# A change to a kernel

A Trainium2 kernel in raw Bass. Each change is traced through the code before it is run; then its result is given, and at the end why.

## The inputs

From the reference program:

~~~python
D_MODEL = 2048
BATCH = 1
SEQ = 256
DEPTH = 1
HEAD_DIM = 128
ROPE_THETA = 10000.0
NORM_EPS = 1e-6
Q_BLOCK = 128
NEG_INF = -1e30
TINY = 1e-30
NSA_HEADS = 8
NSA_KV_GROUPS = 2
NSA_HPG = NSA_HEADS // NSA_KV_GROUPS
CMP_BLOCK = 32
CMP_STRIDE = 16
CMP_HIDDEN = 256
SEL_BLOCK = 64
SEL_TOPK = 16
SEL_Q_CHUNK = 32
FORCED_SCORE = 1e4
WINDOW = 512
FOX_HEADS = 8
PEER_HEADS = 8
PEER_N_KEYS = 128
PEER_N_EXPERTS = PEER_N_KEYS * PEER_N_KEYS
PEER_KEY_DIM = 256
PEER_HALF = PEER_KEY_DIM // 2
PEER_TOPK = 16
PEER_TOKEN_CHUNK = 128
NSA_Q_W = NSA_HEADS * HEAD_DIM
NSA_KV_W = NSA_KV_GROUPS * HEAD_DIM
NSA_GATE_W = 3 * NSA_HEADS
FOX_W = FOX_HEADS * HEAD_DIM
IN_WIDTHS = (NSA_Q_W, NSA_KV_W, NSA_KV_W, NSA_KV_W, NSA_KV_W, NSA_KV_W, NSA_KV_W, NSA_GATE_W, FOX_W, FOX_W, FOX_W, FOX_HEADS, D_MODEL, D_MODEL)
IN_TOTAL = sum(IN_WIDTHS)
kernel_name = 'nsa_fox_peer_hybrid_block'
_drawn_inputs = setup_inputs
def setup_inputs(seed: int = 0) -> dict:
    key = jax.random.key(seed)
    ks = jax.random.split(key, 24)
    f32 = jnp.float32
    def nrm(k, shape, scale):
        return jax.random.normal(k, shape, f32) * scale
    return {
        'x': nrm(ks[0], (BATCH, SEQ, D_MODEL), 1.0),
        'norm_mix_gain': 1.0 + nrm(ks[1], (DEPTH, D_MODEL), 0.05),
        'w_in': nrm(ks[2], (DEPTH, D_MODEL, IN_TOTAL), D_MODEL ** -0.5),
        'nsa_gate_bias': nrm(ks[3], (DEPTH, NSA_GATE_W), 0.1),
        'fox_forget_bias': 3.0 + nrm(ks[4], (DEPTH, FOX_HEADS), 0.5),
        'merge_gate_bias': nrm(ks[5], (DEPTH, 2 * D_MODEL), 0.1),
        'k_cmp_pos': nrm(ks[6], (DEPTH, CMP_BLOCK, HEAD_DIM), 0.1),
        'k_cmp_w1': nrm(ks[7], (DEPTH, CMP_BLOCK * HEAD_DIM, CMP_HIDDEN), (CMP_BLOCK * HEAD_DIM) ** -0.5),
        'k_cmp_w2': nrm(ks[8], (DEPTH, CMP_HIDDEN, HEAD_DIM), CMP_HIDDEN ** -0.5),
        'v_cmp_pos': nrm(ks[9], (DEPTH, CMP_BLOCK, HEAD_DIM), 0.1),
        'v_cmp_w1': nrm(ks[10], (DEPTH, CMP_BLOCK * HEAD_DIM, CMP_HIDDEN), (CMP_BLOCK * HEAD_DIM) ** -0.5),
        'v_cmp_w2': nrm(ks[11], (DEPTH, CMP_HIDDEN, HEAD_DIM), CMP_HIDDEN ** -0.5),
        'w_up_nsa': nrm(ks[12], (DEPTH, NSA_Q_W, D_MODEL), NSA_Q_W ** -0.5),
        'w_up_fox': nrm(ks[13], (DEPTH, FOX_W, D_MODEL), FOX_W ** -0.5),
        'w_out': nrm(ks[14], (DEPTH, D_MODEL, D_MODEL), D_MODEL ** -0.5),
        'norm_ffn_gain': 1.0 + nrm(ks[15], (DEPTH, D_MODEL), 0.05),
        'peer_w_query': nrm(ks[16], (DEPTH, D_MODEL, PEER_HEADS * PEER_KEY_DIM), D_MODEL ** -0.5),
        'peer_sub_keys_1': nrm(ks[17], (DEPTH, PEER_HEADS, PEER_N_KEYS, PEER_HALF), PEER_HALF ** -0.5),
        'peer_sub_keys_2': nrm(ks[18], (DEPTH, PEER_HEADS, PEER_N_KEYS, PEER_HALF), PEER_HALF ** -0.5),
        'peer_expert_down': nrm(ks[19], (DEPTH, PEER_N_EXPERTS, D_MODEL), D_MODEL ** -0.5),
        'peer_expert_up': nrm(ks[20], (DEPTH, PEER_N_EXPERTS, D_MODEL), 0.5),
        'norm_final_gain': 1.0 + nrm(ks[21], (D_MODEL,), 0.05),
    }
def setup_inputs(seed=0):
    import zlib
    import numpy as np
    out = dict(_drawn_inputs(seed))
    spreads = {}
    factors = {'nsa_gate_bias': 2.92, 'k_cmp_pos': 4.273}
    for name, (base, spread) in spreads.items():
        noise = np.random.default_rng([zlib.crc32(name.encode()), seed]).standard_normal(out[name].shape)
        drawn = base * np.exp(spread * noise) if base else spread * noise
        out[name] = jnp.asarray(drawn.astype(out[name].dtype))
    for name, factor in factors.items():
        out[name] = (out[name] * factor).astype(out[name].dtype)
    return out
~~~

## The kernel

This version passes the check below. Parts that the changes do not touch are left out, as marked.

~~~python
from contextlib import ExitStack
import numpy as np
import concourse.bass as bass
from concourse import mybir
F32 = mybir.dt.float32
F32R = mybir.dt.float32r
U32 = mybir.dt.uint32
ALU = mybir.AluOpType
ACT = mybir.ActivationFunctionType
AX_X = mybir.AxisListType.X
P = 128
SEQ = 256
D = 2048
HALVES = SEQ // P
HD = 128
ROT = HD // 2
KC = D // P
NSA_H, GROUPS, HPG = 8, 2, 4
# ... lines 19 to 24 stand in the diff
TINY = 1e-30
GELU_C0, GELU_C1 = 0.7978845608028654, 0.044715
PEER_H, NKEYS, TOPK = 8, 128, 16
SLOTS = PEER_H * TOPK
LOWEST = -3.0e38
Q_N, KV_C, KV_S, KV_W, G_N = 0, 1024, 1536, 2048, 2560
Q_F, V_F, F_F, G_A = 2584, 4632, 5656, 5664
NGATE = 3 * NSA_H
CT = {}
def _columns():
# ... lines 35 to 41 stand in the diff
NCONST = _columns()
def const_table():
    t = np.zeros((P, NCONST + NKEYS), np.float32)
    t[:, NCONST:] = np.arange(NKEYS)
    def put(name, a):
        lo, hi = CT[name]
        t[:a.shape[0], lo:hi] = a.reshape(a.shape[0], -1)
    i = np.arange(P)
    put("ident", np.eye(P, dtype=np.float32))
    put("tri", (i[:, None] <= i[None, :]).astype(np.float32))
    causal = np.where(i[None, :] <= i[:, None], 0.0, NEG)
    put("mask", np.concatenate([causal, np.zeros((P, P)), causal], axis=1))
    freq = np.float32(10000.0) ** (-np.arange(0, HD, 2, dtype=np.float32) / np.float32(HD))
    ang = np.arange(SEQ, dtype=np.float32)[:, None] * freq[None, :]
    put("cos", np.cos(ang).reshape(HALVES, P, ROT).transpose(1, 0, 2))
    put("sin", np.sin(ang).reshape(HALVES, P, ROT).transpose(1, 0, 2))
    end = np.arange(NCMP) * CMP_STRIDE + CMP_BLOCK - 1
    angc = end.astype(np.float32)[:, None] * freq[None, :]
    put("cosc", np.cos(angc))
    put("sinc", np.sin(angc))
    seen = (end[None, None, :] <= (i[:, None, None] + P * np.arange(HALVES)[None, :, None]))
    put("c01", seen.astype(np.float32))
    put("cneg", np.where(seen, 0.0, NEG))
    put("iota", np.tile(np.arange(TOPK), (P, 1)))
    sel = np.zeros((2 * FOX_H, FOX_H))
# ... lines 67 to 72 stand in the diff
GATES0, UPS0, OUT0, QRY0, NBLK = 11, 19, 23, 27, 31
CMP_AFTER = 4
W_IN_COL = [Q_N, Q_N + 512, KV_C, KV_S, KV_W, Q_F, Q_F + 512, Q_F + 1024, Q_F + 1536, V_F, V_F + 512]
TRANSPOSED = {2, 5, 6, 7, 8}
UNITS = [("fox", h) for h in range(FOX_H)] + [(b, h) for h in range(NSA_H) for b in ("sel", "win")]
# ... lines 78 to 80 left out
GS = 8
# ... lines 82 to 86 left out
NG = (DENSE[0] + DENSE[1]) // GS
SPREAD_G = 20
# ... lines 89 to 93 left out
def build(nc, x, norm_mix_gain, w_in, nsa_gate_bias, fox_forget_bias, merge_gate_bias, k_cmp_pos, k_cmp_w1,
          k_cmp_w2, v_cmp_pos, v_cmp_w1, v_cmp_w2, w_up_nsa, w_up_fox, w_out, norm_ffn_gain, peer_w_query,
          peer_sub_keys_1, peer_sub_keys_2, peer_expert_down, peer_expert_up, norm_final_gain, consts, out):
    with ExitStack() as ctx:
        def sem(name):
            return ctx.enter_context(nc.semaphore(name))
        base = -(-nc.sbuf_base // 512) * 512
        def at(name, shape, kb, dt=F32):
            n = int(np.prod(shape[1:])) * 4
            assert base + kb * 1024 + n <= nc.sbuf_usable_end, name
            return nc.alloc_sbuf_tensor_at(name, shape, dt, offset=int(base + kb * 1024))
# ... lines 105 to 107 left out
        ones = at("ones", [P, P], 6)
# ... lines 109 to 111 left out
        def tile(*dims, dt=F32, parts=P):
            n = int(np.prod(dims))
            a = small[0:parts, cut[0]:cut[0] + n]
            cut[0] += n
            assert cut[0] <= 896
            if len(dims) > 1:
                names = "abcd"[:len(dims)]
                a = a.rearrange(f"p ({' '.join(names)}) -> p {' '.join(names)}", **dict(zip(names, dims)))
            return a if dt == F32 else a.bitcast(dt)
        def const(name, parts=P):
            lo, hi = CT[name]
            return ct[0:parts, lo:hi]
        ident = const("ident")
        act_hi = at("act_hi", [P, KC, SEQ], 10, F32R)
        act_lo = at("act_lo", [P, KC, SEQ], 26, F32R)
        raw = at("raw", [P, PIECES, KPP, 512], 42)
        w_hi = at("w_hi", [P, 2, KPP, 512], 74, F32R)
# ... lines 129 to 139 left out
        kswT = at("kswT", [P, 2, GROUPS, SEQ], 154)
        kvcT = at("kvcT", [P, 2, GROUPS, SEQ], 158)
        pcT = at("pcT", [NCMP, 2, SEQ], 158)
        xres = at("xres", [P, HALVES, D], 138)
        o_hi = at("o_hi", [P, 16, SEQ], 162, F32R)
# ... lines 145 to 151 stand in the diff
        prob = at("prob", [P, P_RING, 384], 194)
        pT = at("pT", [P, 2, 384], 200)
        gf_raw = at("gf_raw", [P, KC, 32], 194)
# ... lines 155 to 157 left out
        abT = at("abT", [2 * FOX_H, 2, SEQ], 203)
        w2 = at("w2", [P, 2, 2, HD], 205)
# ... lines 160 to 200 left out
        bias32 = tile(32)
# ... lines 202 to 205 left out
        ez = tile(HALVES, FOX_H)
        lz = tile(HALVES, FOX_H)
        lf = tile(HALVES, FOX_H)
        tg = tile(HALVES, NGATE)
        gate = tile(HALVES, NGATE)
        ab = tile(2, HALVES, 2 * FOX_H)
        kcT = tile(GROUPS, NCMP)
        negmax = tile(NU, 2)
        psums = tile(NU, 2)
        prec = tile(NU, 2)
        pscale = tile(NU, 2)
        cmx, csum, crec = tile(16), tile(16), tile(16)
# ... lines 218 to 223 stand in the diff
        hidT = at("hidT", [P, 2, 2, GROUPS * NCMP], 202)
        cp = at("cp", [P, 4, HALVES, NSA_H, NCMP], 138)
        psum = ctx.enter_context(nc.psum_tensor("psum", [P, 8, 512], F32))
        x_loaded = [sem(f"x_loaded{half}") for half in range(HALVES)]
        setup_loaded = sem("setup_loaded")
        late_loaded = sem("late_loaded")
        raw_loaded = [sem(f"raw_loaded{p}") for p in range(PIECES)]
# ... lines 231 to 237 left out
        const_done = sem("const_done")
# ... lines 239 to 257 left out
        cum_ps = sem("cum_ps")
        ab_done = sem("ab_done")
        ab_ps = sem("ab_ps")
# ... lines 261 to 266 stand in the diff
        hidT_ps = sem("hidT_ps")
        hidT_done = sem("hidT_done")
        kvc_ps = sem("kvc_ps")
# ... lines 270 to 282 left out
        hi_done = sem("hi_done")
        lo_done = sem("lo_done")
        piece_used = sem("piece_used")
# ... lines 286 to 318 left out
        numT_done = sem("numT_done")
# ... lines 320 to 322 left out
        w_ps = sem("w_ps")
        wT_done = sem("wT_done")
# ... lines 325 to 341 left out
        w_in_v = w_in[0].rearrange("(k p) n -> p k n", p=P)
# ... lines 343 to 355 left out
        SCORE_BANKS = ((2, 3, 6, 7), (4, 5, 6, 7))
        def uses(b):
            return b + 1 + 2 * (1 if not isinstance(b, int) or b > CMP_AFTER else 0)
# ... lines 359 to 382 left out
        def _(sp):
            sp.dma_start(x_in[:, 0, :], x_v[:, 0, :]).then_inc(x_loaded[0], 16)
            sp.dma_start(x_in[:, 1, :], x_v[:, 1, :]).then_inc(x_loaded[1], 16)
            for dst, src in ((rows[0:32, 0, :], merge_gate_bias[0].rearrange("(c p) -> c p", p=P)),
# ... lines 387 to 389 left out
                sp.dma_start(dst, src).then_inc(setup_loaded, 16)
            def load(b, src, first=False):
                for p in range(PIECES):
                    if not first:
                        sp.wait_ge(lo_done, 4 * (b - 1) + p + 1)
                    sp.dma_start(raw[:, p], src(p)).then_inc(raw_loaded[p], 16)
            def w_in_piece(col):
                return lambda p: w_in_v[:, KPP * p:KPP * p + KPP, col]
            for b in range(GATES0):
                col = W_IN_COL[b]
                if b == CMP_AFTER + 1:
                    for kv, w1 in enumerate((k_cmp_w1, v_cmp_w1)):
                        w1_v = w1[0].rearrange("(r d) h -> d r h", d=HD)
                        for p in range(PIECES):
# ... lines 404 to 407 left out
                            sp.dma_start(raw[:, p].rearrange("p k n -> p (k n)").rearrange("p (r h) -> p r h", h=CMP_HID),
                                         w1_v[:, 8 * p:8 * p + 8, :]).then_inc(raw_loaded[p], 16)
                    for p in range(PIECES):
                        sp.wait_ge(cmp_used, PIECES + p + 1)
                        sp.dma_start(raw[:, p], w_in_piece(slice(col, col + 512))(p)).then_inc(raw_loaded[p], 16)
# ... lines 413 to 438 left out
            sp.dma_start(final_row[:], norm_final_gain.unsqueeze(0).partition_broadcast(P)).then_inc(row_loaded, 16)
# ... lines 440 to 442 left out
                    sp.dma_start(out_v[:, half, cs], xn[:, half, cs]).then_inc(stored, 16)
            sp.wait_ge(stored, 2 * 16 * HALVES)
        @block.tensor
# ... lines 446 to 451 stand in the diff
            def transpose_x(src, n0, chunks):
                for k in chunks:
# ... lines 454 to 457 left out
                    for half in range(HALVES):
                        ins = nc.tensor.transpose(psum[:, X_BANKS[n0 > 0][k % 4], half * P:(half + 1) * P],
                                                  src[:, half, k * P:(k + 1) * P], ident)
                    ins.then_inc(xT_ps, 1)
            def nat_piece(hi, lo, p, banks, n=512, kpp=KPP, w0=0):
                for k in range(kpp):
                    kk = kpp * p + k
                    for half in range(HALVES):
# ... lines 466 to 469 left out
                        last = mm(o, act_lo[:, kk, t], hi[:, k, :], start=False, stop=kk == KC - 1)
                return last
            def tr_piece(hi, lo, ahi, alo, k0, bank, nk):
                for k in range(KPP):
                    kk = k0 + k
                    for c in range(4):
# ... lines 476 to 480 left out
                        last = mm(o, lo[:, k, cs], ahi[:, kk, :], start=False, stop=kk == nk - 1)
                return last
            def weight_block(b, par, kind, before=None, behind=None):
                bank = (2 if kind in ("nat", "tr") else 4) * par
                for p in range(PIECES):
# ... lines 486 to 491 left out
                    if kind in ("nat", "out"):
                        last = nat_piece(hi, lo, p, [psum[:, bank, :], psum[:, bank + 1, :]])
                    elif kind in ("tr", "qry"):
                        last = tr_piece(hi, lo, act_hi, act_lo, KPP * p, bank, KC)
                    else:
                        fox = p // 2
                        last = tr_piece(hi, lo, o_hi[:, 8 * fox:8 * fox + 8], o_lo[:, 8 * fox:8 * fox + 8],
                                        KPP * (p % 2), bank + 2 * fox, 2 * KPP)
                    last.then_inc(piece_used, 1)
# ... lines 501 to 507 left out
            def after(b):
                if b == 1:
# ... lines 510 to 512 left out
                    for k in range(KC):
                        mm(o, gf_hi[:, k, :], act_hi[:, k, :], start=k == 0, stop=False)
                        mm(o, gf_hi[:, k, :], act_lo[:, k, :], start=False, stop=False)
                        last = mm(o, gf_lo[:, k, :], act_hi[:, k, :], start=False, stop=k == KC - 1)
                    last.then_inc(gf_ps, 1)
                if b == 2:
                    pe.wait_ge(gfT_done, 1)
                    for half in range(HALVES):
                        ins = nc.tensor.transpose(psum[:, 7, half * 32:half * 32 + 32], gfT[:, half * P:(half + 1) * P],
                                                  ident[0:32, 0:32])
                    ins.then_inc(gfz_ps, 1)
                if b == 4:
                    pe.wait_ge(lf_done, 1)
                    tri = const("tri")
                    mm(psum[:, 5, 0:8], tri, lf[:, 0, :], start=True, stop=True)
                    mm(psum[:, 5, 8:16], ones[:], lf[:, 0, :], start=True, stop=False)
                    mm(psum[:, 5, 8:16], tri, lf[:, 1, :], start=False, stop=True).then_inc(cum_ps, 1)
                    pe.wait_ge(flat_done, 1)
                    pe.wait_ge(gz_done, 1)
                    for kv in range(2):
                        for p in range(PIECES):
# ... lines 534 to 544 stand in the diff
                            ins = nc.tensor.transpose(psum[0:16, 4, x_ * SEQ + half * P:x_ * SEQ + (half + 1) * P],
                                                      ab[:, x_, half, :], ident)
                    ins.then_inc(ab_ps, 1)
                if b == 6:
                    pe.wait_ge(gy_done, 1)
                    for kv in range(2):
                        for hc in range(2):
                            c = (2 * kv + hc) * GROUPS * NCMP
                            ins = nc.tensor.transpose(psum[:, 7, c:c + GROUPS * NCMP], hid2[:, kv, hc * P:(hc + 1) * P],
                                                      ident[0:GROUPS * NCMP, 0:GROUPS * NCMP])
                    ins.then_inc(hidT_ps, 1)
                if b == 7:
                    pe.wait_ge(hidT_done, 1)
                    pe.wait_ge(late_loaded, 16 * NLATE)
                    for kv in range(2):
                        for g in range(GROUPS):
                            for hc in range(2):
                                last = mm(psum[0:NCMP, 6, kv * 256 + g * HD:kv * 256 + (g + 1) * HD],
                                          hidT[:, kv, hc, g * NCMP:(g + 1) * NCMP], w2[:, kv, hc, :],
                                          start=hc == 0, stop=hc == 1)
                    last.then_inc(kvc_ps, 1)
# ... lines 566 to 596 left out
                if b == 10:
# ... lines 598 to 600 left out
                    for half in range(HALVES):
                        for h in range(NSA_H):
                            last = mm(psum[:, 7, (half * NSA_H + h) * 16:(half * NSA_H + h) * 16 + NCMP],
                                      qnT[:, h, half * P:(half + 1) * P], kcT[:, h // HPG, :],
                                      start=half == 0 and h == 0, stop=True)
                    last.then_inc(cs_ps, 1)
# ... lines 607 to 613 left out
            def score(u):
# ... lines 615 to 621 left out
                for half in range(HALVES):
                    n = P * (half + 1)
                    o = S[:, P * half:P * half + n]
                    last = mm(o, q[:, half * P:(half + 1) * P], k[:, 0:n], start=True, stop=kind != "fox")
                    if kind == "fox":
                        last = mm(o, aug[:, h, half * P:(half + 1) * P], abT[:, 1, 0:n], start=False, stop=True)
                last.then_inc(score_ps, 1)
# ... lines 629 to 702 left out
            def key_scores(half, pair):
                for j in range(4 * pair, 4 * pair + 4):
                    last = mm(psum[:, SCORE_BANKS[half][pair], (j % 4) * NKEYS:(j % 4 + 1) * NKEYS],
# ... lines 706 to 724 left out
            for pair in range(4):
                last = key_scores(1, pair)
            last.then_inc(ks_ps, 1)
            def numbers_T(half):
                pe.wait_ge(num_done, half + 1)
                if half > 0:
                    pe.wait_ge(numT_done, half)
                for l in range(2):
                    ins = nc.tensor.transpose(psum[:, 0, l * P:(l + 1) * P], key12[:, l, :], ident)
                ins.then_inc(num_ps, 1)
            def weights_T(half):
                pe.wait_ge(w_done, half + 1)
                if half > 0:
# ... lines 738 to 743 stand in the diff
                if not first:
                    pe.wait_ge(W_out, b - 1)
                for q in range(BT):
                    ins = mm(psum[:, 2 + par, q * P:(q + 1) * P], oh[0:DENSE[half], 0, par, q, :],
# ... lines 748 to 753 left out
            for c in range(4):
                last = mm(psum[:, 4 + c, :], ident, xres[:, 0, 512 * c:512 * c + 512], start=True, stop=False)
            last.then_inc(xres_in, 1)
            spread(0, 0, 0, first=True)
            spread(1, 0, 1, first=True)
            with pe.Fori(1, NB // 2) as i:
# ... lines 760 to 768 stand in the diff
                pe.wait_ge(u_lo_done, i + 1)
                pe.wait_ge(c_lo_done, i + 1)
                for half in range(HALVES):
                    hi, lo = c_hi[:, q % 2, 1 - half, :], c_lo[q % 2][:, 1 - half, :]
                    for c in range(4):
                        o, n = psum[:, 4 * (1 - half) + c, :], slice(512 * c, 512 * c + 512)
                        mm(o, hi, u_hi[:, q % 2, n], start=first and half == 1, stop=False)
                        mm(o, hi, u_lo[q][:, n], start=False, stop=False)
                        last = mm(o, lo, u_hi[:, q % 2, n], start=False, stop=end)
                    last.then_inc(half_summed if half == 0 else chunk_used, 1)
# ... lines 779 to 786 left out
        def _(pool):
# ... lines 788 to 791 left out
            def rope(x1, x2, cos, sin, t1, t2, done, count):
                tt = nc.gpsimd.tensor_tensor
                seq(tt(t1, x1, sin, ALU.mult))
                seq(tt(t2, x2, sin, ALU.mult))
                pool.wait_ge(pool_seq, n[0])
                seq(tt(x1, x1, cos, ALU.mult))
                seq(tt(x2, x2, cos, ALU.mult))
                pool.wait_ge(pool_seq, n[0])
                seq(tt(x1, x1, t2, ALU.subtract))
                pool.wait_ge(pool_seq, n[0])
                tt(x2, x2, t1, ALU.add).then_inc(done, 1)
                pool.wait_ge(done, count)
# ... lines 804 to 809 stand in the diff
            rope(qn[:, :, :, 0:ROT], qn[:, :, :, ROT:HD], table("cos", NSA_H), table("sin", NSA_H),
                 rt[:, 0], rt[:, 1], roped, 1)
            pool.wait_ge(actA, 5)
            pool.wait_ge(dveA, 5)
            for sw in range(2):
                rope(kvsw[:, :, sw, 0:GROUPS, 0:ROT], kvsw[:, :, sw, 0:GROUPS, ROT:HD], table("cos", GROUPS),
                     table("sin", GROUPS), rt[:, 0, :, 0:GROUPS], rt[:, 1, :, 0:GROUPS], roped, sw + 2)
            def ctable(name):
                return const(name, NCMP).unsqueeze(1).to_broadcast([NCMP, GROUPS, ROT])
# ... lines 819 to 828 left out
            for t in range(NG * GS):
                half, slot = t // SLOTS, t % SLOTS
                if slot % (2 * TOPK) == 0:
                    pool.wait_ge(eidx_done, t // (2 * TOPK) + 1)
# ... lines 833 to 836 left out
                else:
                    pool.wait_ge(piece_used, 4 * NBLK)
# ... lines 839 to 849 left out
        def _(act):
# ... lines 851 to 858 left out
            def norm_stats(src, junk, i, half):
                seq(A(junk[:, half, :], src[:, half, :], ACT.Square, accum_out=ss[:, i:i + 1]))
# ... lines 861 to 865 left out
                    A(act_hi[:, k, :], psum[:, X_BANKS[n0 > 0][k % 4], 0:SEQ], ACT.Copy,
                      scale=cols[:, gain + k:gain + k + 1]).then_inc(act_hi_done, 1)
            act.wait_ge(const_done, 1)
# ... lines 869 to 893 stand in the diff
                two = bank.rearrange("p (c t) -> p c t", t=SEQ)
                if b < 2:
                    dst = qn[:, 0, 4 * b:4 * b + 4, :].rearrange("p h d -> p (h d)")
                elif b == 2:
                    dst, bank = kvcT[:, 0], two
                elif b < 5:
                    dst = kvsw[:, 0, b - 3].rearrange("p h d -> p (h d)")
                elif b < 9:
                    dst, bank = qkfT[:, 4 * (b - 5):4 * (b - 5) + 2, :], two
                elif b < 11:
                    dst = vf[:, 0, 512 * (b - 9):512 * (b - 9) + 512]
                else:
                    c = b - QRY0
                    dst, bank = qT[:, 4 * c:4 * c + 2, :], psum[:, 4 * (b % 2), :].rearrange("p (c t) -> p c t", t=SEQ)
                nc.scalar.copy(dst, bank).then_inc(actA, 1)
            def hook(b):
                if b == 2:
                    act.wait_ge(gf_ps, 1)
                    nc.scalar.copy(gfT[:], psum[0:32, 7, 0:SEQ]).then_inc(gfT_done, 1)
                if b == 3:
                    act.wait_ge(fx_done, 1)
                    seq(A(ez[:], az[:], ACT.Exp, scale=-1.0))
                    seq(A(tg[:], gz[:, :, 0:NGATE], ACT.Tanh, scale=0.5))
                    act.wait_ge(act_seq, n[0])
# ... lines 918 to 926 stand in the diff
                    A(hid2[:], hid1[:], ACT.Tanh, scale=GELU_C0).then_inc(gelu_tanh, 1)
                if b == 7:
                    act.wait_ge(hidT_ps, 1)
                    nc.scalar.copy(hidT[:].rearrange("p v c n -> p (v c n)"), psum[:, 7, 0:4 * GROUPS * NCMP]).then_inc(hidT_done, 1)
                if b == 8:
                    act.wait_ge(kvc_ps, 1)
                    nc.scalar.copy(kc[:].rearrange("p g d -> p (g d)"), psum[0:NCMP, 6, 0:256]).then_inc(kc_done, 1)
                if b == 9:
                    for f in range(2):
                        act.wait_ge(fill_ps, f + 1)
                        nc.scalar.copy(qnT[:, 2 * f:2 * f + 2, :].rearrange("p h t -> p (h t)"), psum[:, 4 + f, :]).then_inc(fillA, 1)
                if b == 10:
                    act.wait_ge(fill_ps, 5)
                    nc.scalar.copy(kswT[:, 0].rearrange("p g t -> p (g t)"), psum[:, 4, :]).then_inc(fillA, 1)
# ... lines 941 to 947 stand in the diff
                    split_x(0, MIX_G, 1)
                hi_piece(b, 1)
                if b >= 1:
# ... lines 951 to 954 left out
                hi_piece(b, 2)
                if b == 0:
                    split_x(0, MIX_G, 3)
                hi_piece(b, 3)
                if b == 0:
                    act.wait_ge(late_loaded, 16 * NLATE)
                    nc.scalar.copy(gf_hi[:], gf_raw[:]).then_inc(gf_hi_done, 1)
# ... lines 962 to 968 left out
            def pT_out(u):
# ... lines 970 to 972 left out
                nc.scalar.copy(pT[:, u % 2, :], psum[:, 2 + u % 2, 0:384]).then_inc(pT_done, 1)
            def head_hi(hs):
                act.wait_ge(pv_done, last_unit(hs) + 1)
                nc.scalar.copy(o_hi[:, o_place(hs), :], psum[:, 4 + hs % 2, 0:SEQ]).then_inc(o_hi_done, 1)
            done_at = {last_unit(hs) + 3: hs for hs in range(16)}
            hi_piece(GATES0, 0)
            for t in range(NU + 4):
# ... lines 980 to 983 left out
                if t < NU:
                    exp_unit(t)
                    kind, h = UNITS[t]
                    if kind == "sel":
                        act.wait_ge(pcT_ps, h + 1)
                        if h >= 2:
                            act.wait_ge(pv_done, FOX_H + 2 * (h - 2) + 1)
                        nc.scalar.copy(pcT[:, h % 2, :], psum[0:NCMP, 6, 0:SEQ]).then_inc(pcT_done, 1)
# ... lines 992 to 996 left out
            def gate_evac(b, par):
                g = b - GATES0
                for c in range(4):
                    src = psum[:, 2 * par + c // 2, (c % 2) * SEQ:(c % 2 + 1) * SEQ]
                    if isinstance(b, int):
                        dst, bias = gateT[:, 4 * g + c, :], hbias[:, 4 * g + c:4 * g + c + 1]
                    else:
                        dst = gateT[:, bass.ds(g * 4 + c, 1), :].rearrange("p o t -> p (o t)")
# ... lines 1005 to 1013 left out
            def gates_block(b, par):
                def middle():
                    act.wait_ge(piece_used, b * 4)
# ... lines 1017 to 1037 left out
            act.dma_start(ffn_row[:], norm_ffn_gain.partition_broadcast(P)).then_inc(fin_loaded, 16)
# ... lines 1039 to 1051 left out
            for f in range(4):
                act.wait_ge(keyT_ps, f + 1)
                nc.scalar.copy(keysT[:, 4 * f:4 * f + 4, :].rearrange("p j k -> p (j k)"), psum[:, 6 + f % 2, :]).then_inc(keyT_done, 1)
# ... lines 1055 to 1077 left out
            def final_stats(half):
                i = 2 * HALVES + half
                if half == 0:
                    act.wait_ge(half_summed, NKEYS)
                    src = psum[:, 4:8, :].rearrange("p k n -> p (k n)")
                else:
                    act.wait_ge(x2_done, 1)
                    src = xres[:, 1, :]
# ... lines 1086 to 1092 left out
            def numbers_out(half):
                act.wait_ge(num_ps, half + 1)
                nc.scalar.copy(numT[:, half].rearrange("p l t -> p (l t)"), psum[:, 0, 0:2 * P]).then_inc(numT_done, 1)
# ... lines 1096 to 1102 left out
            def weights_out(half):
                act.wait_ge(w_ps, half + 1)
                nc.scalar.copy(wT[0:DENSE[half]], psum[0:DENSE[half], 1, 0:P]).then_inc(wT_done, 1)
# ... lines 1106 to 1129 left out
            def u_high(i):
# ... lines 1131 to 1135 left out
                nc.scalar.copy(u_hi[:, i % 2, :], u_raw[i % 4][:]).then_inc(u_hi_done, 1)
# ... lines 1137 to 1146 left out
            def c_high(i):
                if i >= 2:
                    act.wait_ge(chunk_used, i - 1)
                nc.scalar.copy(c_hi[:, i % 2], W[:, :, i, :]).then_inc(c_hi_done, 1)
# ... lines 1151 to 1175 left out
        def _(dve):
            V = nc.vector
            tt, ts, stt = V.tensor_tensor, V.tensor_scalar, V.scalar_tensor_tensor
            n = [0]
            def seq(ins):
                ins.then_inc(dve_seq, 1)
                n[0] += 1
# ... lines 1183 to 1188 stand in the diff
            def inverse_rms(i0, count):
                dve.wait_ge(squares, count)
                seq(V.reciprocal(rstd[:, i0:i0 + HALVES], rms[:, i0:i0 + HALVES]))
                settle()
            def scale_rows(dst, src, i0, q):
                cs = slice(512 * q, 512 * q + 512)
                for half in range(HALVES):
                    ins = ts(dst[:, half, cs], src[:, half, cs], rstd[:, i0 + half:i0 + half + 1], None, ALU.mult)
# ... lines 1197 to 1210 left out
            def lo_piece(b, p):
                dve.wait_ge(hi_done, b * 4 + (p + 1))
                tt(w_lo[:, p % 2], raw[:, p], f32(w_hi[:, p % 2]), ALU.subtract).then_inc(lo_done, 1)
            def evac(b):
                dve.wait_ge(piece_used, 4 * (b + 1))
                bank = psum[:, bank_of(b) + 1, :]
                two = bank.rearrange("p (c t) -> p c t", t=SEQ)
                if b < 2:
                    dst = qn[:, 1, 4 * b:4 * b + 4, :].rearrange("p h d -> p (h d)")
                elif b == 2:
                    dst, bank = kvcT[:, 1], two
                elif b < 5:
                    dst = kvsw[:, 1, b - 3].rearrange("p h d -> p (h d)")
                elif b < 9:
                    dst, bank = qkfT[:, 4 * (b - 5) + 2:4 * (b - 5) + 4, :], two
                elif b < 11:
                    dst = vf[:, 1, 512 * (b - 9):512 * (b - 9) + 512]
# ... lines 1228 to 1236 left out
                else:
                    c = b - QRY0
                    dst, bank = qT[:, 4 * c + 2:4 * c + 4, :], two
                V.tensor_copy(dst, bank).then_inc(dveA, 1)
            def hook(b):
                if b == 3:
                    dve.wait_ge(gfz_ps, 1)
                    dve.wait_ge(late_loaded, 16 * NLATE)
                    tt(gz[:], psum[:, 7, 0:64].rearrange("p (h c) -> p h c", c=32),
                       bias32.unsqueeze(1).to_broadcast([P, HALVES, 32]), ALU.add).then_inc(gz_done, 1)
                    dve.wait_ge(gz_done, 1)
                    f = gz[:, :, NGATE:32]
                    seq(ts(nz[:], f, -1.0, None, ALU.mult))
                    settle()
                    tt(az[:], f, nz[:], ALU.max).then_inc(fx_done, 1)
                    dve.wait_ge(actA, 3)
                    dve.wait_ge(dveA, 3)
                    for kv, pc0 in ((0, KPOS), (1, VPOS)):
                        tok = kvcT[:, kv].rearrange("p g (n r) -> p r g n", r=CMP_STRIDE)
                        for m in range(2):
# ... lines 1257 to 1263 stand in the diff
                    dve.wait_ge(gt_done, 1)
                    stt(lf[:], gz[:, :, NGATE:32], 0.0, lz[:], ALU.min, ALU.subtract).then_inc(lf_done, 1)
                    seq(ts(gate[:], tg[:], 0.5, 0.5, ALU.mult, ALU.add))
                if b == 5:
                    dve.wait_ge(cum_ps, 1)
                    c_ = psum[:, 5, 0:16].rearrange("p (h c) -> p h c", c=FOX_H)
                    ts(ab[:, 0, :, 0:FOX_H], c_, 1.0 / SCALE, None, ALU.mult)
                    ts(ab[:, 1, :, FOX_H:], c_, -1.0 / SCALE, None, ALU.mult).then_inc(ab_done, 1)
                if b == 6:
                    dve.wait_ge(ga_done, 2)
                    seq(tt(hid1[:], hid[:], hid[:], ALU.mult))
# ... lines 1275 to 1277 left out
                    tt(hid1[:], hid2[:], hid[:], ALU.mult).then_inc(gelu_in, 1)
# ... lines 1279 to 1282 left out
                if b == 8:
                    dve.wait_ge(kc_done, 1)
                    V.tensor_copy(vc.rearrange("p g d -> p (g d)"), psum[0:NCMP, 6, 256:512]).then_inc(vc_done, 1)
                if b == 9:
                    for f in (2, 3):
                        dve.wait_ge(fill_ps, f + 1)
                        V.tensor_copy(qnT[:, 2 * f:2 * f + 2, :].rearrange("p h t -> p (h t)"), psum[:, 4 + f, :]).then_inc(fillD, 1)
                if b == 10:
                    dve.wait_ge(fill_ps, 6)
                    V.tensor_copy(kswT[:, 1].rearrange("p g t -> p (g t)"), psum[:, 5, :]).then_inc(fillD, 1)
            for b in range(GATES0):
# ... lines 1294 to 1310 left out
                if b == 0:
                    dve.wait_ge(gf_hi_done, 1)
                    tt(gf_lo[:], gf_raw[:], f32(gf_hi[:]), ALU.subtract).then_inc(gf_lo_done, 1)
# ... lines 1314 to 1340 left out
            def head_lo(hs):
                dve.wait_ge(o_hi_done, hs + 1)
                o = o_place(hs)
                tt(o_lo[:, o, :], psum[:, 4 + hs % 2, 0:SEQ], f32(o_hi[:, o, :]), ALU.subtract).then_inc(o_lo_done, 1)
# ... lines 1345 to 1349 left out
            def cmp_before_exp():
# ... lines 1351 to 1359 left out
                tt(cp[:, 0], cp[:, 1], over_blocks(cmx), ALU.subtract).then_inc(c2_done, 1)
            def cmp_after_exp():
# ... lines 1362 to 1373 left out
                tt(cp[:, 3], cp[:, 2], over_blocks(crec), ALU.mult).then_inc(pc_done, 1)
# ... lines 1375 to 1394 left out
            def up_out(c):
                b = UPS0 + c
                dve.wait_ge(piece_used, 4 * (b + 1))
                dve.wait_ge(actA, UPS0)
                bank = bank_of(b)
                for x_, o in ((0, up_a), (1, up_b)):
                    ps = psum[:, bank + 2 * x_:bank + 2 * x_ + 2, :].rearrange("p k t -> p (k t)")
                    g = gateT[:, 16 * x_ + 4 * c:16 * x_ + 4 * c + 4, :].rearrange("p k t -> p (k t)")
                    last = stt(o[:].rearrange("p k t -> p (k t)"), g, 1.0, ps, ALU.add, ALU.mult)
                last.then_inc(dveA, 1)
                dve.wait_ge(dveA, b - 7)
                tt(up_a[:], up_a[:], up_b[:], ALU.add).then_inc(up_sum, 1)
# ... lines 1407 to 1435 left out
            def top_lists(half, h):
# ... lines 1437 to 1441 left out
                if h % 2 == 1 and (half == 0 or h == PEER_H - 1):
                    V.sem_inc(topk_read, 1)
# ... lines 1444 to 1450 left out
            def topk_end(half, h0, h1):
# ... lines 1452 to 1455 left out
                tt(g, top[:, half, hs], top[:, half, hs, 0:1].to_broadcast([P, nh, TOPK]), ALU.subtract).then_inc(soft_in, 1)
# ... lines 1457 to 1465 left out
                iota = const("iota").unsqueeze(1).to_broadcast([P, ns, TOPK])
# ... lines 1467 to 1478 left out
                V.tensor_copy(eidx[:, half, ks], eidf[:, ks]).then_inc(eidx_done, 1)
                if h1 == PEER_H:
                    V.sem_inc(num_done, 1)
# ... lines 1482 to 1494 left out
            V.tensor_reduce(ss[:, HALVES:2 * HALVES], ss4[:], AX_X, ALU.add).then_inc(ms_done, 1)
# ... lines 1496 to 1547 left out
            def gelu_inner(half, lo, hi, g1, g2):
# ... lines 1549 to 1553 left out
                tt(g1, g2, a, ALU.mult).then_inc(inner_done, 1)
# ... lines 1555 to 1578 left out
            def u_low(i):
                dve.wait_ge(u_hi_done, i + 1)
                tt(u_lo[i % 4][:], u_raw[i % 4][:], f32(u_hi[:, i % 2, :]), ALU.subtract).then_inc(u_lo_done, 1)
            def c_low(i):
                dve.wait_ge(c_hi_done, i + 1)
                tt(c_lo[i % 2][:], W[:, :, i, :], f32(c_hi[:, i % 2]), ALU.subtract).then_inc(c_lo_done, 1)
# ... lines 1585 to 1600 left out
            def residual():
                dve.wait_ge(chunk_used, NKEYS)
                tt(xres[:, 1, :], psum[:, 0:4, :].rearrange("p k n -> p (k n)"), xres[:, 1, :], ALU.add).then_inc(x2_done, 1)
# ... lines 1604 to 1628 left out
            for G in range(NG):
                if G == SPREAD_G:
                    dve.wait_ge(numT_done, 2)
                    dve.wait_ge(wT_done, 1)
                for q in range(4 if G == 0 else 0, GS):
                    dot(G, q)
                    if G >= SPREAD_G:
                        t, n_ = GS * (G - SPREAD_G) + q, GS * (NG - SPREAD_G)
# ... lines 1637 to 1692 left out
~~~

## The check

Each version is built for the chip and then run in the instruction-level simulator with its race detector on. The run must end, and the outputs must be finite and agree with the reference within bounds. A version can fail by a data race, a semaphore race, a deadlock, NaN or inf, wrong values, a read of memory that it has not written, or a refusal by the build. The simulator fills memory that was never written with NaN and refuses most reads of bytes that still belong to an earlier tile.

## Change 1, to the kernel above

~~~diff
--- before.py
+++ after.py
@@ -19,6 +19,7 @@
 FOX_H = 8
 CMP_STRIDE, CMP_BLOCK, CMP_HID = 16, 32, 256
 NCMP = SEQ // CMP_STRIDE - CMP_BLOCK // CMP_STRIDE + 1
+CMP_ROWS = 32
 SCALE = float(HD) ** -0.5
 EPS = 1e-6
 NEG = -1e30
@@ -35,7 +36,7 @@
     at = 0
     for name, n in (("ident", P), ("tri", P), ("mask", 384), ("cos", HALVES * ROT), ("sin", HALVES * ROT),
                     ("cosc", ROT), ("sinc", ROT), ("c01", HALVES * NCMP), ("cneg", HALVES * NCMP),
-                    ("iota", TOPK), ("augsel", FOX_H)):
+                    ("iota", TOPK), ("augsel", FOX_H), ("fold", CMP_ROWS)):
         CT[name] = (at, at + n)
         at += n
     return at
@@ -67,6 +68,7 @@
     for h in range(FOX_H):
         sel[h, h] = sel[FOX_H + h, h] = 1.0
     put("augsel", sel)
+    put("fold", np.tile(np.eye(CMP_ROWS), (P // CMP_ROWS, 1)))
     return t
 PIECES = 4
 KPP = 4
@@ -145,7 +147,7 @@
         o_lo = at("o_lo", [P, 16, SEQ], 178, F32R)
         x_in = at("x_in", [P, HALVES, D], 162)
         rt = at("rt", [P, 2, HALVES, NSA_H, ROT], 178)
-        flat = at("flat", [P, 2, CMP_BLOCK, GROUPS, NCMP], 186)
+        flat = at("flat", [P, 2, CMP_BLOCK, CMP_ROWS], 186)
         aug = at("aug", [2 * FOX_H, FOX_H, SEQ], 186)
         xn = at("xn", [P, HALVES, D], 162)
         qT = at("qT", [P, 2 * PEER_H, SEQ], 178)
@@ -218,6 +220,7 @@
         kc = at("kc", [NCMP, GROUPS, HD], 196)
         crt = at("crt", [NCMP, 2, GROUPS, ROT], 197)
         vc = rows[0:NCMP, 0:2, :]
+        hidp = at("hidp", [P, 2, CMP_HID], 196)
         hid = at("hid", [GROUPS * NCMP, 2, CMP_HID], 194)
         hid1 = at("hid1", [GROUPS * NCMP, 2, CMP_HID], 198)
         hid2 = at("hid2", [GROUPS * NCMP, 2, CMP_HID], 200)
@@ -261,6 +264,8 @@
         abT_done = sem("abT_done")
         flat_done = sem("flat_done")
         cmp_used = sem("cmp_used")
+        hidp_done = sem("hidp_done")
+        hid_ps = sem("hid_ps")
         ga_done = sem("ga_done")
         gt_done = sem("gt_done")
         gy_done = sem("gy_done")
@@ -446,6 +451,9 @@
         def _(pe):
             def mm(*a, **k):
                 return nc.tensor.matmul(*a, skip_group_check=True, **k)
+            pe.wait_ge(const_done, 1)
+            for _ in range(48):
+                mm(psum[:, 6, 0:P], ones[:], ones[:], start=True, stop=True)
             pe.wait_ge(setup_loaded, 16 * NSETUP)
             nc.tensor.transpose(psum[:, 7, 0:64], rows[:, 0, :], ident[0:64, 0:64])
             nc.tensor.transpose(psum[:, 7, 64:128], rows[:, 1, :], ident[0:64, 0:64]).then_inc(cols_ps, 1)
@@ -534,11 +542,16 @@
                             pe.wait_ge(raw_loaded[p], 16 * (CMP_AFTER + 2 + kv))
                             w1 = raw[:, p].rearrange("p k n -> p (k n)").rearrange("p (r h) -> p r h", h=CMP_HID)
                             for r in range(8):
-                                last = mm(psum[0:GROUPS * NCMP, 6 + kv, 0:CMP_HID],
-                                          flat[:, kv, 8 * p + r, :, :].rearrange("p g n -> p (g n)"), w1[:, r, :],
-                                          start=p == 0 and r == 0, stop=p == PIECES - 1 and r == 7)
+                                at_ = CMP_ROWS * (r % 4)
+                                last = mm(psum[at_:at_ + CMP_ROWS, 6 + kv, 0:CMP_HID], flat[:, kv, 8 * p + r, :], w1[:, r, :],
+                                          start=p == 0 and r < 4, stop=p == PIECES - 1 and r >= 4)
                             last.then_inc(cmp_used, 1)
                 if b == 5:
+                    pe.wait_ge(hidp_done, 1)
+                    for kv in range(2):
+                        last = mm(psum[0:GROUPS * NCMP, 6 + kv, CMP_HID:2 * CMP_HID],
+                                  const("fold")[:, 0:GROUPS * NCMP], hidp[:, kv, :], start=True, stop=True)
+                    last.then_inc(hid_ps, 1)
                     pe.wait_ge(ab_done, 1)
                     for x_ in range(2):
                         for half in range(HALVES):
@@ -738,6 +751,9 @@
                     pe.wait_ge(wT_done, half)
                 n = DENSE[half]
                 nc.tensor.transpose(psum[0:n, 1, 0:P], gw[:, half].rearrange("p h s -> p (h s)")[:, 0:n], ident).then_inc(w_ps, 1)
+            def keep_warm(n_):
+                for _ in range(n_):
+                    mm(psum[:, 1, P:2 * P], ident, ident, start=True, stop=True)
             def spread(b, half, par, first=False):
                 pe.wait_ge(oh_ready, b + 1)
                 pe.wait_ge(oh2_ready, b + 1)
@@ -760,9 +776,11 @@
                 for q in range(2):
                     spread(i * 2 + q, 0, q)
             weights_T(1)
+            keep_warm(4)
             with pe.Fori(NB // 2, NB) as i:
                 for q in range(2):
                     spread(i * 2 + q, 1, q)
+                    keep_warm(3 + q)
             pe.wait_ge(W_out, 2 * NB)
             pe.wait_ge(wT_done, 2)
             def up_chunk(i, q, first=False, end=False):
@@ -804,6 +822,15 @@
             def table(name, heads):
                 t = const(name).rearrange("p (h r) -> p h r", h=HALVES)
                 return t.unsqueeze(2).to_broadcast([P, HALVES, heads, ROT])
+            def ld(dst, src):
+                pool.dma_start(dst, src).then_inc(late_loaded, 16)
+            pool.wait_ge(raw_loaded[1], 16)
+            ld(bias32[:, 0:NGATE], nsa_gate_bias.partition_broadcast(P))
+            ld(bias32[:, NGATE:32], fox_forget_bias.partition_broadcast(P))
+            ld(gf_raw[:, :, 0:NGATE], w_in_v[:, :, G_N:G_N + NGATE])
+            ld(gf_raw[:, :, NGATE:32], w_in_v[:, :, F_F:F_F + FOX_H])
+            ld(w2[:, 0], k_cmp_w2[0].rearrange("(c p) d -> p c d", p=P))
+            ld(w2[:, 1], v_cmp_w2[0].rearrange("(c p) d -> p c d", p=P))
             pool.wait_ge(setup_loaded, 16 * NSETUP)
             pool.wait_ge(actA, 2)
             pool.wait_ge(dveA, 2)
@@ -869,25 +896,18 @@
             sqrt_table()
             act.wait_ge(x_loaded[0], 16)
             seq(A(sq[:, 0, :], x_in[:, 0, :], ACT.Square, accum_out=ss[:, 0:1]))
-            def ld(dst, src):
-                act.dma_start(dst, src).then_inc(late_loaded, 16)
-            ld(bias32[:, 0:NGATE], nsa_gate_bias.partition_broadcast(P))
-            ld(bias32[:, NGATE:32], fox_forget_bias.partition_broadcast(P))
-            ld(gf_raw[:, :, 0:NGATE], w_in_v[:, :, G_N:G_N + NGATE])
-            ld(gf_raw[:, :, NGATE:32], w_in_v[:, :, F_F:F_F + FOX_H])
-            ld(w2[:, 0], k_cmp_w2[0].rearrange("(c p) d -> p c d", p=P))
-            ld(w2[:, 1], v_cmp_w2[0].rearrange("(c p) d -> p c d", p=P))
+            def hi_piece(b, p):
+                act.wait_ge(raw_loaded[p], uses(b) * 16)
+                if not (isinstance(b, int) and b == 0 and p < 2):
+                    act.wait_ge(piece_used, b * 4 + (p - 1))
+                nc.scalar.copy(w_hi[:, p % 2], raw[:, p]).then_inc(hi_done, 1)
+            hi_piece(0, 0)
             act.wait_ge(half_sum, 1)
             act.wait_ge(act_seq, n[0])
             A(rms[:, 0:HALVES], ss[:, 0:HALVES], ACT.Sqrt, bias=eps[:, 0:1], scale=1.0 / D).then_inc(squares, 1)
             act.wait_ge(cols_ps, 1)
             nc.scalar.copy(cols[:], psum[:, 7, 0:P]).then_inc(cols_done, 1)
             act.wait_ge(cols_done, 1)
-            def hi_piece(b, p):
-                act.wait_ge(raw_loaded[p], uses(b) * 16)
-                if not (isinstance(b, int) and b == 0 and p < 2):
-                    act.wait_ge(piece_used, b * 4 + (p - 1))
-                nc.scalar.copy(w_hi[:, p % 2], raw[:, p]).then_inc(hi_done, 1)
             def evac(b):
                 act.wait_ge(piece_used, 4 * (b + 1))
                 bank = psum[:, bank_of(b), :]
@@ -918,9 +938,11 @@
                     A(lz[:], ez[:], ACT.Ln, bias=1.0).then_inc(gt_done, 1)
                 if b == 5:
                     act.wait_ge(cmp_used, 8)
+                    nc.scalar.copy(hidp[:], psum[:, 6:8, 0:CMP_HID]).then_inc(hidp_done, 1)
+                if b == 6:
+                    act.wait_ge(hid_ps, 1)
                     for kv in range(2):
-                        nc.scalar.copy(hid[:, kv, :], psum[0:GROUPS * NCMP, 6 + kv, 0:CMP_HID]).then_inc(ga_done, 1)
-                if b == 6:
+                        nc.scalar.copy(hid[:, kv, :], psum[0:GROUPS * NCMP, 6 + kv, CMP_HID:2 * CMP_HID]).then_inc(ga_done, 1)
                     act.wait_ge(ab_ps, 1)
                     nc.scalar.copy(abT[:].rearrange("p x t -> p (x t)"), psum[0:2 * FOX_H, 4, :]).then_inc(abT_done, 1)
                     act.wait_ge(gelu_in, 1)
@@ -941,7 +963,8 @@
                     act.wait_ge(kcT_ps, 1)
                     nc.scalar.copy(kcT.rearrange("p g n -> p (g n)"), psum[:, 6, 0:2 * NCMP]).then_inc(kcT_done, 1)
             for b in range(GATES0):
-                hi_piece(b, 0)
+                if b > 0:
+                    hi_piece(b, 0)
                 if b == 0:
                     split_x(0, MIX_G, 0)
                 if b == 0:
@@ -1183,6 +1206,7 @@
             def settle():
                 dve.wait_ge(dve_seq, n[0])
             V.memset(ones[:], 1.0)
+            V.memset(flat[:, :, :, GROUPS * NCMP:CMP_ROWS], 0.0)
             V.memset(ab[:, 0, :, FOX_H:], 1.0)
             V.memset(ab[:, 1, :, 0:FOX_H], 1.0)
             V.memset(eps, EPS).then_inc(const_done, 1)
@@ -1257,7 +1281,7 @@
                             rs = slice(CMP_STRIDE * m, CMP_STRIDE * (m + 1))
                             pe_ = cols[:, pc0 + CMP_STRIDE * m:pc0 + CMP_STRIDE * (m + 1)]
                             for g in range(GROUPS):
-                                ins = tt(flat[:, kv, rs, g, :], tok[:, :, g, m:m + NCMP],
+                                ins = tt(flat[:, kv, rs, g * NCMP:(g + 1) * NCMP], tok[:, :, g, m:m + NCMP],
                                          pe_.unsqueeze(2).to_broadcast([P, CMP_STRIDE, NCMP]), ALU.add)
                     ins.then_inc(flat_done, 1)
                 if b == 4:
~~~

### Trace

1. Hunks in order.
- `CMP_ROWS = 32`, and a `fold` entry of 32 columns in the constant table, filled with four stacked 32×32 identities.
- `flat` becomes [P,2,32,32] at 186. `hidp` [P,2,256] is new at 196. Semaphores `hidp_done` and `hid_ps` are new.
- PE start: 48 matmuls of `ones` into bank 6, columns 0:128, after `const_done`.
- `after(4)`: the compression matmuls go to four 32-row strips of banks 6 and 7. `after(5)`: a fold matmul writes columns 256:512 of those banks.
- `keep_warm`: matmuls into bank 1, columns 128:256, after `weights_T(1)` and inside the second spread loop.
- The six late loads move from the ACT queue to the Pool queue, behind `raw_loaded[1]`.
- ACT: `hi_piece(0, 0)` is issued earlier. Hook 5 copies `hidp`, hook 6 copies `hid`.
- DVE: a memset of `flat` columns 30:32, and the `flat` writes are re-indexed.

2. Constant table. The widths are 128+128+384+128+128+64+64+30+30+16+8 = 1108, now 1140. With the 128 key numbers that is 1268 columns, 5072 bytes. The offset of `ct` is in an omitted line. `fold` has 128 rows and reshapes to 128×32, so `put` fits. Growth is 128 bytes, and offsets follow `CT` and `NCONST`.

3. `flat` bytes. 2·32·32·4 = 8192, so 186 to 194 KiB. `gf_raw` starts at 194, `rt` ends at 186 (178 + 8) and `x_in` ends at 178. Could the early memset hit another writer? ACT's compute starts behind `act.wait_ge(const_done, 1)`, which the later `eps` memset on the same strict-FIFO engine increments. `aug` and `o_lo` share this place, with uses that come later than `flat`. Real columns: g=0 writes 0:15 and g=1 writes 15:30, so 30:32 keep the memset zero. All 32 stationary columns are defined.

4. Warm-up on PE. `ones` is memset before the `const_done` increment. Bank 6 has no earlier printed reader, and later PE writes to it follow in program order. `start=True` on each leaves finite data.

5. Strip matmuls. For p=0, r=0..3 the outputs are partitions 0:32, 32:64, 64:96 and 96:128 with start set; r=4..7 accumulate into the same four. For p=1 to 3 nothing has start; the last, p=3 r=7, stops strip 3. Does one strip's start clear another's bits? The Trainium skill's PSUM page makes the zero region the bank times the quadrants written, and each strip is exactly one quadrant. Its TensorE page permits output starts of 0/32/64/96. K=128, M=32, N=256 fits half a bank. Before them, `gz_done` orders the DVE read of bank 7.

6. Fold. ACT copies `psum[:, 6:8, 0:CMP_HID]`, shape [128,2,256], after `cmp_used` 8, and every row was written. PE waits `hidp_done` 1, then `fold[:, 0:30]` sums rows m, m+32, m+64, m+96. The result lands at rows 0:30, columns 256:512; ACT has finished with that bank by then. In hook 6 ACT waits `hid_ps` 1 and makes two `ga_done` increments, matching the DVE's `ga_done` 2. PE's next write to bank 7, in `after(6)`, waits `gy_done`, at the end of the GELU chain that starts from `hid`.

7. `hidp` place: 2048 bytes, 196 to 198. `kc` (196) is written by ACT after `kvc_ps`, which PE reaches after its `hidp` reads; `crt` is for the rope of the compressed keys, after `kc`. `hid` ends at 196 and `hid1` starts at 198. Whatever the omitted lines put at 196 for `gf_hi`, PE read it in `after(1)`, ahead of `cmp_used` 8.

8. Deadlock in hooks 5 and 6? PE `after(5)` needs hook 5, which needs only `after(4)`. Hook 6 already waited on `ab_ps` from `after(5)`, and `hid_ps` comes earlier in the same place. No cycle among the printed waits.

9. Late loads. Pool waits `raw_loaded[1]` ≥ 16. The second load of piece 1 is issued only after `lo_done`, behind the first's use, so only the first DMA can complete that count. Consumers wait for the full `16 * NLATE`. The Pool needs nothing from ACT at this point, so ACT's wait at block 0 can finish. `gf_raw` loads make 128·16 = 2048 short runs each, legal but slow.

10. Earlier `hi_piece(0, 0)`: it waits `raw_loaded[0]` only and makes the same first `hi_done` increment. Its `def` precedes the call, and the loop skips b=0, so the count stays four per block.

11. `keep_warm`. PE runs `weights_T(1)`: after `wT_done` 1 it transposes into `psum[0:n, 1, 0:P]` and increments `w_ps` to 2. The next PE instructions are four `mm(psum[:, 1, P:2 * P], ident, ident, ...)`, with no wait. ACT's `weights_out(1)` waits `w_ps` 2 and then reads `psum[0:DENSE[half], 1, 0:P]`. Are the two ordered? `w_ps` releases the read but does not hold back PE's following writes. The only later PE wait on that copy is `pe.wait_ge(wT_done, 2)`, after the loop.

12. Do disjoint columns save it? Bytes 0:512 are read and 512:1024 are written, in the same 2 KiB bank and in quadrant 0 at least, since the write covers all 128 partitions. The PSUM page says a TensorE write and a ScalarE read in one bank × quadrant collide even at disjoint columns, with an error and wrong reader data. The kernel shows the same caution: in hook 8 DVE waits `kc_done` before reading columns 256:512 of bank 6 while ACT reads 0:256.

13. Loop trips. At i = NB/2, `spread` waits `oh_ready` and `oh2_ready`, then `keep_warm(3)` and `keep_warm(4)` follow. Their producers are largely omitted, so these may come after the copy. That cannot help the first four matmuls, which stand before any such wait. The first-half transpose is unaffected, because `weights_T(1)` waits `wT_done` 1.

14. Weighing. The compression split, fold, moved loads and reordered split close on printed lines. The `keep_warm(4)` writes to bank 1 are unordered with ACT's copy of the second weights from the same bank, on every schedule. No value error precedes it. The forecast is a PSUM bank conflict; the remaining doubt is whether disjoint columns are held against it.

Verdict before the run: it fails with a data race (chance of passing: 24 in 100).

### Result

The version failed with a data race.

~~~text
PsumBankConflict: PSUM bank conflict (core 0): Activation READ(psum) and the earlier PE WRITE(psum) both use PSUM bank 1, partitions 0-31, and nothing orders them: the earlier instruction is PE instruction #5681 and engine Activation is only synchronized with PE instructions through #5677.
Prior Instruction I-4992 :  PE Matmult out=[dt.float32@psum_set+640:[[4096, 128], [1, 128]]] in=[dt.float32@ct_49_set:[[1140, 128], [1, 128]], dt.float32@ct_49_set:[[1140, 128], [1, 128]]] start_tensor_calc=True stop_tensor_calc=True tile_size=(128, 128) tile_position=(0, 0) 
Current Instruction I-7700 : ACT TensorCopy wait:S[w_ps]>=2 out=[dt.float32@wT_116_set:[[128, 80], [1, 128]]] in=[dt.float32@psum_set+512:[[4096, 80], [1, 128]]]  update:S[wT_done]++1
~~~

## Trying a fix

Steps 11 and 12 found it: PE #5681 is the last of the four `keep_warm(4)` writes to bank 1, and ACT's `w_ps` ≥ 2 copy covers PE only through #5677. PE needs `wT_done` 2 before the first write; that also orders the loop's `keep_warm` calls.

~~~diff
--- before.py
+++ after.py
@@ -777,4 +777,5 @@
                     spread(i * 2 + q, 0, q)
             weights_T(1)
+            pe.wait_ge(wT_done, 2)
             keep_warm(4)
             with pe.Fori(NB // 2, NB) as i:
~~~

`weights_out(1)` raises `wT_done` to 2 when its copy is complete, so every warming write follows the read of bank 1. The risk is a deadlock if ACT reaches that copy only after second-half spreads. Those spreads likely need the second weights through `oh_ready`, so a cycle is unlikely. The count 2 is already waited for after the loop. What remains is a later fault that this one hid. Chance of passing: 88 in 100.

The patched version passed the check.

The run confirms that `wT_done` 2 before `keep_warm(4)` cures the race; the patched version was not run on a chip. No deadlock arose, as the forecast guessed from left-out lines. Given up is the overlap of the four matmuls with ACT's copy. They could also stand in `weights_T(1)`, between its `wT_done` 1 wait and the transpose, with the new wait before the loop. No run tested the other hunks alone.

## Why change 1 failed

The rule is bank × quadrant, not columns, from the Trainium skill's PSUM page. Before the change no printed PE line wrote to bank 1 between the second transpose and `pe.wait_ge(wT_done, 2)` after the loop: the printed write of `spread` goes to banks `2 + par`. On a chip an overlap would raise a collision error and give the reader wrong data, by the same page (not run here).

The trace in hindsight. Steps 11 and 12 decided it, and they hold. The recounts hold too: 1108 + 32 = 1140, `flat` 8192 bytes, `hidp` 2048. The 1268 columns of step 2 are the host table; the operand in the message has rows of 1140. The result settles the doubt of step 14: disjoint columns are held against the pair. Step 13 stays open, as the `oh_ready` producers are omitted; in the patched version the loop's filler no longer depends on them. Step 7's remark on `gf_hi` and the later use of `crt` rested on left-out lines. The patched version passed, so no second fault was hidden that the check finds.

To carry over. When filler matmuls are added right after a PE write whose semaphore releases another engine's PSUM read, check that PE waits for that read, directly or through another wait that implies it, before writing the same bank and quadrant, even at other columns.
